# A change to a kernel

A Trainium2 kernel in Tile for eight cores. Each change is traced through the code before it is run; then its result is given, and at the end why.

## The inputs

From the reference program:

~~~python
D_MODEL = 2048
BATCH = 1
SEQ = 256
DEPTH = 1
EPS = 1e-6
D_MIX = D_MODEL
D_CONV = D_MIX // 4
CONV_WIDTH = 31
D_GLA = D_MIX // 2
GLA_HEADS = 4
GLA_DK = D_GLA // 2 // GLA_HEADS
GLA_DV = D_GLA // GLA_HEADS
GLA_KEY = GLA_HEADS * GLA_DK
GLA_RANK = 16
GLA_GATE_NORMALIZER = 16.0
GLA_CHUNK = 64
D_FOX = D_MIX - D_CONV - D_GLA
FOX_HEADS = 4
FOX_DH = D_FOX // FOX_HEADS
FOX_BLOCK = 128
IN_SPLITS = (D_CONV, D_CONV, GLA_KEY, GLA_KEY, D_GLA, D_GLA, GLA_RANK, D_FOX, D_FOX, D_FOX, FOX_HEADS)
D_IN = 2 * D_CONV + 2 * GLA_KEY + 2 * D_GLA + GLA_RANK + 3 * D_FOX + FOX_HEADS
N_GROUPS = 4
EXPERTS_PER_GROUP = 8
D_EXPERT = D_MODEL // 4
TOP_K_INNER = 2
kernel_name = 'hymba_style_conv_gla_fox_hmoe'
_drawn_inputs = setup_float32
def setup_float32(seed: int = 0) -> dict:
    key = jax.random.key(0)
    ks = jax.random.split(key, 24)
    f32 = jnp.float32
    nrm = lambda k, shape, s: jax.random.normal(k, shape, f32) * s
    L = DEPTH
    return {
        'x': nrm(ks[0], (BATCH, SEQ, D_MODEL), 1.0),
        'norm1_g': 1.0 + nrm(ks[1], (L, D_MODEL), 0.02),
        'w_in': nrm(ks[2], (L, D_MODEL, D_IN), D_MODEL ** -0.5),
        'conv_w': nrm(ks[3], (L, CONV_WIDTH, D_CONV), CONV_WIDTH ** -0.5),
        'conv_b': nrm(ks[4], (L, D_CONV), 0.01),
        'conv_ln_g': 1.0 + nrm(ks[5], (L, D_CONV), 0.02),
        'conv_ln_b': nrm(ks[6], (L, D_CONV), 0.01),
        'gla_w2': nrm(ks[7], (L, GLA_RANK, GLA_KEY), GLA_RANK ** -0.5),
        'gla_b2': nrm(ks[8], (L, GLA_KEY), 0.01),
        'gla_norm_g': 1.0 + nrm(ks[9], (L, GLA_DV), 0.02),
        'fox_f_b': 2.0 + nrm(ks[10], (L, FOX_HEADS), 0.5),
        'w_out': nrm(ks[11], (L, D_MIX, D_MODEL), D_MIX ** -0.5),
        'norm2_g': 1.0 + nrm(ks[12], (L, D_MODEL), 0.02),
        'router_group_w': nrm(ks[13], (L, D_MODEL, N_GROUPS), D_MODEL ** -0.5),
        'router_group_b': nrm(ks[14], (L, N_GROUPS), 0.01),
        'router_expert_w': nrm(ks[15], (L, N_GROUPS, D_MODEL, EXPERTS_PER_GROUP), D_MODEL ** -0.5),
        'router_expert_b': nrm(ks[16], (L, N_GROUPS, EXPERTS_PER_GROUP), 0.01),
        'ffn_w_gate': nrm(ks[17], (L, N_GROUPS, EXPERTS_PER_GROUP, D_MODEL, D_EXPERT), D_MODEL ** -0.5),
        'ffn_w_up': nrm(ks[18], (L, N_GROUPS, EXPERTS_PER_GROUP, D_MODEL, D_EXPERT), D_MODEL ** -0.5),
        'ffn_w_down': nrm(ks[19], (L, N_GROUPS, EXPERTS_PER_GROUP, D_EXPERT, D_MODEL), D_EXPERT ** -0.5),
        'final_norm_g': 1.0 + nrm(ks[20], (D_MODEL,), 0.02),
    }
def setup_float32(seed=0):
    import zlib
    import numpy as np
    out = dict(_drawn_inputs(seed))
    spreads = {}
    factors = {'conv_b': 5.547,
     'conv_ln_g': 17.144,
     'conv_ln_b': 34.989,
     'gla_b2': 24.744,
     'gla_norm_g': 13.041,
     'router_group_b': 14.442,
     'router_expert_b': 14.041,
     'final_norm_g': 8.21,
     'fox_f_b': 3.196,
     'norm2_g': 4.461}
    for name, (base, spread) in spreads.items():
        noise = np.random.default_rng([zlib.crc32(name.encode()), seed]).standard_normal(out[name].shape)
        drawn = base * np.exp(spread * noise) if base else spread * noise
        out[name] = __import__('jax').numpy.asarray(drawn.astype(out[name].dtype))
    for name, factor in factors.items():
        out[name] = (out[name] * factor).astype(out[name].dtype)
    return out
def setup_inputs():
    return {k: jnp.asarray(v).astype(jnp.bfloat16) for k, v in setup_float32(0).items()}
~~~

## The kernel

This version passes the check below. Parts that the changes do not touch are left out, as marked.

~~~python
from contextlib import ExitStack
from concourse import mybir
import concourse.bass as bass
F32 = mybir.dt.float32
F16 = mybir.dt.float16
BF = mybir.dt.bfloat16
I32 = mybir.dt.int32
ALU = mybir.AluOpType
ACTF = mybir.ActivationFunctionType
AX = mybir.AxisListType
ET = mybir.EngineType
EPS = 1e-6
GROUPS = [list(range(8))]
ALL8 = ("core_a", "core_b", "hbm")
BIG = 1e30
CAP = 64
NW, NL = 6, 3
OUTSTANDING = 4
def input_shard_spec():
    ex = (None, ("core_a", "core_b"), "hbm", None, None)
    return {"w_out": (None, ALL8, None), "ffn_w_gate": ex, "ffn_w_up": ex, "ffn_w_down": ex}
def kernel(tc, ins, outs):
    nc = tc.nc
    V, A, G, PE, SP = nc.vector, nc.scalar, nc.gpsimd, nc.tensor, nc.sync
    out = outs[0]
    pid = nc.partition_id()
    role = (pid // 2 + 1) // 2
    def ts2(eng, o, i, s1, s2, op0, op1):
        return eng.tensor_scalar(out=o, in0=i, scalar1=s1, scalar2=s2, op0=op0, op1=op1)
    with ExitStack() as st, nc.allow_low_precision(reason="0/1 sums and fp16 values"):
        cst = st.enter_context(tc.sbuf_pool(name="cst", bufs=1))
        wts = st.enter_context(tc.sbuf_pool(name="wts", bufs=NW))
        mid = st.enter_context(tc.sbuf_pool(name="mid", bufs=1))
        psp = st.enter_context(tc.psum_pool(name="psp", bufs=8))
        def bank(dt=F32):
            return psp.tile([128, 512 if dt == F32 else 1024], dt, name="bk", tag="bk")
        compute = {e: role for e in (ET.PE, ET.Activation, ET.DVE, ET.Pool)}
        tc.switch_hint(compute, 3, "role")
        mhalf = cst.tile([128, 2], F32, name="mhalf")
        G.memset(mhalf[:], -0.5)
        def dep(a, b, cls):
            a, b = (getattr(x, "ins", x) for x in (a, b))
            tc.add_manual_dep(a, b.name, mybir.DependencyInfo(cls, mybir.DependencyReason.DATA), reason="order")
        def order_after(a, b):
            dep(a, b, mybir.DependencyClass.NoSync)
        def rsq(o):
            return G.tensor_tensor(out=o, in0=o, in1=mhalf[0:o.shape[0], 0:o.shape[1]], op=ALU.pow)
        early = tc.sbuf_pool(name="early", bufs=1)
        ep = early.__enter__()
        xt = ep.tile([128, 2, 2048], BF, name="xt")
        for i in range(2):
            (A if i else SP).dma_start(out=xt[:, i, :], in_=ins["x"][0, i * 128:(i + 1) * 128, :])
        pa = cst.tile([20, 128], BF, name="pa")
        SP.dma_start(out=pa[0:16, :], in_=ins["norm1_g"][0].rearrange("(k p) -> k p", p=128))
        cwa = ep.tile([31, 512], BF, name="cwa")
        w2a = ep.tile([16, 512], BF, name="w2a")
        pb = cst.tile([30, 128], BF, name="pb")
        fb = cst.tile([1, 4], BF, name="fb")
        def row_params(names, r0):
            for name, n in names:
                SP.dma_start(out=pb[r0:r0 + n, :], in_=ins[name][0].rearrange("(k p) -> k p", p=128))
                r0 += n
        w0 = ep.tile([128, 16, 256], BF, name="w0")
        w1 = ep.tile([128, 16, 256], BF, name="w1")
        w2 = ep.tile([128, 16, 256], BF, name="w2")
        w3 = ep.tile([128, 16, 16], BF, name="w3")
        win = ins["w_in"][0]
        def snap(v, hi):
            return SP.snap(nc.s_assert_within(v, 0, hi, skip_runtime_bounds_check_because="a function of the core index, in range for all 8"))
        def wl(dst, off):
            n = dst.shape[2]
            SP.dma_start(out=dst, in_=win[:, bass.ds(snap(off, 5652 - n), n)].rearrange("(k p) c -> p k c", p=128))
        me = SP.partition_id()
        ph, h2 = snap(me % 2, 1), snap(me // 2, 3)
        rr = snap((h2 + 1) // 2, 2)
# ... lines 76 to 79 left out
        wl(w0[:, :, 128:256], oq + 128 + 384 * gla)
        SP.dma_start(out=cwa[:], in_=ins["conv_w"][0])
        SP.dma_start(out=pa[16:20, :], in_=ins["gla_b2"][0].rearrange("(k p) -> k p", p=128))
        SP.dma_start(out=w2a[:], in_=ins["gla_w2"][0])
        wl(w0[:, :, 0:128], oq)
        row_params((("conv_b", 4), ("conv_ln_g", 4), ("conv_ln_b", 4), ("gla_norm_g", 2)), 0)
        SP.dma_start(out=fb[:], in_=ins["fox_f_b"][:, :])
        b5 = snap(512 + 256 * me, 4096)
        wl(w1[:], b5 + 1024 * rr + 528 * fox)
        row_params((("norm2_g", 16),), 14)
        wl(w2[:], b5 + 2048 * rr - 1008 * fox)
        wo = mid.tile([128, 2, 2048], BF, name="wo", tag="m8", bufs=3)
        SP.dma_start(out=wo[:], in_=ins["w_out"][0].rearrange("(k p) c -> p k c", p=128))
        wrg = cst.tile([128, 4, 16], BF, name="wrg")
        wre = cst.tile([128, 4, 4, 32], BF, name="wre")
        rbb = cst.tile([32, 36], BF, name="rbb")
        g2r = cst.tile([128, 4, 4], BF, name="g2r")
        fgb = cst.tile([128, 512], BF, name="fgb")
# ... lines 98 to 105 left out
        def sdma(o, i):
            d = SP.dma_start(out=o, in_=i)
            if len(hist) >= OUTSTANDING:
                dep(d, hist[-OUTSTANDING], mybir.DependencyClass.Sync)
            hist.append(d)
            if small and len(hist) > 2:
                o, i = small.pop(0)
                SP.dma_start(out=o, in_=i)
        def load_w(t, idx):
            if idx < 8:
                src, c0, width = (wg_d, wu_d)[idx // 4], 0, 512
            else:
                src, c0, width = wd_d, 512 * (idx - 8), 512 if idx < 11 else 256
            step = 1024 // width
            for c in range(0, 512, width):
                for kk in range(4):
                    r0 = 128 * kk + (512 * (idx % 4) if idx < 8 else 0)
                    for e in range(0, 4, step):
                        sdma(t[:, 4 * kk + e:4 * kk + e + step, c:c + width], src[e:e + step, r0:r0 + 128, c0 + c:c0 + c + width].rearrange("e p c -> p e c"))
        W = []
        for idx in range(NW):
            t = wts.tile([128, 16, 512], BF, name="wt", tag="wt")
            load_w(t, idx)
            W.append(t)
        ones = cst.tile([128, 128], F32, name="ones")
        V.memset(ones[:], 1.0)
        mean_w = cst.tile([128, 1], F32, name="mean_w")
        V.memset(mean_w[:], 1.0 / 512)
        idf = cst.tile([128, 128], F32, name="idf")
        G.affine_select(out=idf[:], in_=ones[:], pattern=[[-1, 128]], compare_op=ALU.is_equal, fill=0.0, base=0, channel_multiplier=1)
        idh = cst.tile([128, 128], F16, name="idh")
        V.tensor_copy(idh[:], idf[:])
        idb = cst.tile([128, 128], BF, name="idb")
        V.tensor_copy(idb[:], idf[:])
        pidv = nc.vector.partition_id()
        selx = cst.tile([128, 2, 32], BF, name="selx")
# ... lines 142 to 144 left out
        sel = cst.tile([128, 2, 32], F16, name="sel")
# ... lines 146 to 148 left out
        tj = cst.tile([128, 32], F32, name="tj")
        V.tensor_reduce(out=tj[:], in_=idf[:].rearrange("p (j t) -> p t j", j=4), axis=AX.X, op=ALU.add)
        zt = cst.tile([128, 512], BF, name="zt")
        G.memset(zt[:], 0.0)
        last_pe = [None]
        def keep_warm(n):
            b = bank()
            for _ in range(n):
                d = PE.matmul(b[:], zt[:, 0:128], zt[:], start=True, stop=True)
                if last_pe[0] is not None:
                    order_after(d, last_pe[0])
                last_pe[0] = d
        own = cst.tile([128, 1], F32, name="own")
        V.tensor_reduce(out=own[:], in_=selx[:, 0, :], axis=AX.X, op=ALU.add)
        hT = ep.tile([128, 16, 256], F16, name="hT")
        sq = hT[:].rearrange("p k t -> p (k t)").rearrange("p (i d) -> p i d", i=2)
        ss = cst.tile([128, 2, 2], F32, name="ss")
        rs1 = cst.tile([128, 2], F32, name="rs1")
        dgx = cst.tile([128, 2, 128], F16, name="dgx")
        paf = cst.tile([128, 20], F32, name="paf")
# ... lines 169 to 171 left out
        for i in range(2):
# ... lines 173 to 181 left out
            for k in range(16):
                PE.matmul(bks[k // 2][:, 256 * (k % 2) + 128 * i:256 * (k % 2) + 128 * i + 128], xt[:, i, 128 * k:128 * k + 128], dgx[:, i, :], start=True, stop=True)
        for b in range(8):
            v = bks[b][:].rearrange("p (k t) -> p k t", k=2)
            if b % 2 == 0:
                V.tensor_tensor(out=hT[:, 2 * b:2 * b + 2, :], in0=v, in1=g1f[:, 2 * b:2 * b + 2].unsqueeze(2).to_broadcast([128, 2, 256]), op=ALU.mult)
            else:
                for kk in range(2):
                    A.mul(hT[:, 2 * b + kk, :], v[:, kk, :], g1f[:, 2 * b + kk:2 * b + kk + 1])
        xo = cst.tile([128, 512], BF, name="xo")
        bx = bank()
        for i in range(2):
            for j in range(4):
                PE.matmul(bx[32 * j:32 * j + 32, :], selx[:, i, :], xt[:, i, 512 * j:512 * j + 512], start=(i == 0), stop=(i == 1), tile_position=(0, 32 * j))
        A.copy(xo[:], bx[:])
        pcf = cst.tile([128, 8], F32, name="pcf")
        pbf = cst.tile([128, 30], F32, name="pbf")
        g2f = pbf[:, 14:30]
        def late_params():
            bt = bank(BF)
            PE.transpose(bt[:, 0:30], pb[:], idb[0:30, 0:30])
            V.tensor_copy(pbf[:], bt[:, 0:30])
        ut = cst.tile([128, 128], F32, name="ut")
        G.affine_select(out=ut[:], in_=ones[:], pattern=[[1, 128]], compare_op=ALU.is_gt, fill=0.0, base=0, channel_multiplier=-1)
        iot = cst.tile([128, 2, 4, 32], F16, name="iot")
        G.iota(iot[:], pattern=[[32, 2], [0, 4], [1, 32]], base=0, channel_multiplier=0, allow_small_or_imprecise_dtypes=True)
        rsc = cst.tile([128, 2], F32, name="rsc")
        stt = mid.tile([128, 4], F32, name="stt")
        G.memset(stt[:], 0.0)
        mix = mid.tile([128, 2, 256], F16, name="mix")
        stall = mid.tile([128, 8, 4], F32, name="stall")
        yc = ep.tile([128, 2, 256], F32, name="yc")
        def proj_cm(dst, w, c0, n):
            for k in range(16):
                PE.matmul(dst, w[:, k, c0:c0 + n], hT[:, k, :], start=(k == 0), stop=(k == 15))
        def proj_tm(dst, w):
            for i in range(2):
                for k in range(16):
                    PE.matmul(dst[:, 256 * i:256 * i + 256], hT[:, k, 128 * i:128 * i + 128], w[:, k, :], start=(k == 0), stop=(k == 15))
        def conv_arm():
            with tc.sbuf_pool(name="c1", bufs=1) as c1:
                cwr = c1.tile([31, 256], BF, name="cwr")
                V.tensor_copy(cwr[:], cwa[:, bass.ds((pidv % 2) * 256, 256)])
                cwT = c1.tile([128, 2, 31], BF, name="cwT")
                bt = bank(BF)
                for c in range(2):
                    PE.transpose(bt[:, 32 * c:32 * c + 31], cwr[:, 128 * c:128 * c + 128], idb[0:31, 0:31])
                V.tensor_scalar(out=cwT[:], in0=bt[:, 0:64].rearrange("p (c w) -> p c w", c=2)[:, :, 0:31], scalar1=0.5, scalar2=None, op0=ALU.mult)
                dg = c1.tile([128, 2, 31, 128], BF, name="dg")
                for c in range(2):
                    (V if c == 0 else G).tensor_tensor(out=dg[:, c], in0=idb[:].unsqueeze(1).to_broadcast([128, 31, 128]),
                                                       in1=cwT[:, c].unsqueeze(2).to_broadcast([128, 31, 128]), op=ALU.mult)
                th = c1.tile([128, 2, 256], F32, name="th")
                up = c1.tile([128, 2, 286], F16, name="up")
# ... lines 236 to 247 left out
                ysq = c1.tile([128, 2, 256], F32, name="ysq")
                st0 = c1.tile([128, 4], F32, name="st0")
                bs = [None, None]
                def stats(c):
                    bs[c] = bank()
                    for i in range(2):
                        for s_, src in enumerate((yc, ysq)):
                            last_pe[0] = PE.matmul(bs[c][:, 2 * i + s_:2 * i + s_ + 1], src[:, c, 128 * i:128 * i + 128], mean_w[:], start=True, stop=True)
                for c in range(2):
                    by = bank()
                    for w in range(31):
                        PE.matmul(by[:, 0:256], dg[:, c, w, :], up[:, c, w:w + 256], start=(w == 0), stop=(w == 30))
                        if c == 1 and w == 15:
                            stats(0)
                            V.tensor_copy(st0[:], bs[0][:, 0:4])
# ... lines 263 to 267 left out
        def conv_end():
            with tc.sbuf_pool(name="c2", bufs=1) as c2:
                pch = c2.tile([128, 4], F32, name="pch")
                V.tensor_scalar(out=pch[:], in0=pcf[:, 2:6], scalar1=0.5, scalar2=None, op0=ALU.mult)
                s4 = c2.tile([128, 2, 2], F32, name="s4")
                V.tensor_reduce(out=s4[:].rearrange("p i s -> p (i s)"), in_=stall[:].rearrange("p r f -> p f r"), axis=AX.X, op=ALU.add)
                bb = bank()
                for i in range(2):
                    PE.matmul(bb[:, 128 * i:128 * i + 128], s4[:, i, 0:1].to_broadcast([128, 128]), idf[:], start=True, stop=True)
                keep_warm(2)
                m2 = c2.tile([128, 2], F32, name="m2")
# ... lines 279 to 285 left out
                for i in range(2):
                    PE.matmul(br[:, 128 * i:128 * i + 128], m2[:, i:i + 1].to_broadcast([128, 128]), idf[:], start=True, stop=True)
                keep_warm(8)
                ysg = c2.tile([128, 2, 256], F32, name="ysg")
# ... lines 290 to 296 left out
        def gla_arm():
            with tc.sbuf_pool(name="gl", bufs=1) as gl:
                msk = gl.tile([128, 2, 64], F32, name="msk")
                G.memset(msk[:], 0.0)
                G.affine_select(out=msk[0:64, 0, :], in_=ones[0:64, 0:64], pattern=[[1, 64]], compare_op=ALU.is_ge, fill=0.0, base=0, channel_multiplier=-1)
                G.affine_select(out=msk[64:128, 1, :], in_=ones[64:128, 0:64], pattern=[[1, 64]], compare_op=ALU.is_ge, fill=0.0, base=0, channel_multiplier=-1)
                rst = gl.tile([128, 4, 64], F32, name="rst")
                G.memset(rst[:], 1.0)
# ... lines 305 to 307 left out
                alt = gl.tile([16, 256], F16, name="alt")
# ... lines 309 to 311 left out
                w2g = gl.tile([16, 128], BF, name="w2g")
                V.tensor_copy(w2g[:], w2a[:, bass.ds((pidv + 2) % 4 * 128, 128)])
                V.tensor_copy(pcf[:, 0:1], paf[:, bass.ds(16 + (pidv + 2) % 4, 1)])
                PE.matmul(bz[:, 0:256], w2g[:], alt[:], start=True, stop=True)
                proj_cm(bqk[:, 256:512], w0, 128, 128)
                za = gl.tile([128, 256], F32, name="za")
                zm = gl.tile([128, 256], F32, name="zm")
# ... lines 319 to 323 left out
                cum = gl.tile([128, 4, 64], F32, name="cum")
                V.tensor_tensor_scan(cum[:].rearrange("p n c -> p (n c)"), rst[:].rearrange("p n c -> p (n c)"), zm[:], 0.0, ALU.mult, ALU.add)
                ec = gl.tile([128, 4, 64], F32, name="ec")
                ei = gl.tile([128, 4, 64], F32, name="ei")
                ke = gl.tile([128, 4, 64], F32, name="ke")
# ... lines 329 to 333 left out
                qd = gl.tile([128, 256], F32, name="qd")
                ki = gl.tile([128, 256], F32, name="ki")
                ked = gl.tile([128, 256], F16, name="ked")
# ... lines 337 to 343 left out
                vt = gl.tile([128, 2, 256], F16, name="vt")
# ... lines 345 to 348 left out
                ket = gl.tile([128, 2, 128], F16, name="ket")
                A.copy(ket[:], bk[:, 0:256].rearrange("p (i c) -> p i c", i=2))
                bat = bank()
                for i in range(2):
                    PE.matmul(bat[:, 128 * i:128 * i + 128], ki[:, 128 * i:128 * i + 128], qd[:, 128 * i:128 * i + 128], start=True, stop=True)
                att = gl.tile([128, 2, 128], F16, name="att")
                V.tensor_tensor(out=att[:], in0=bat[:, 0:256].rearrange("p (i c) -> p i c", i=2),
# ... lines 356 to 358 left out
                S = [None]
                for n in range(3):
                    bkv = bank()
                    r = 64 * (n % 2)
                    PE.matmul(bkv[:, 0:256], ket[r:r + 64, n // 2, :], vt[r:r + 64, n // 2, :], start=True, stop=True)
                    s = gl.tile([128, 256], F32, name=f"s{n}")
                    if n == 0:
                        V.tensor_copy(s[:], bkv[:, 0:256])
                    else:
                        V.scalar_tensor_tensor(out=s[:], in0=S[n][:], scalar=ec[:, n, 63:64], in1=bkv[:, 0:256], op0=ALU.mult, op1=ALU.add)
                    S.append(s)
                th = gl.tile([128, 2, 256], F32, name="th")
                gs = gl.tile([128, 2, 256], F32, name="gs")
# ... lines 372 to 375 left out
                osq = gl.tile([128, 2, 256], F32, name="osq")
                bo = [bank(), bank()]
                bss = bank()
                for c in range(2):
                    for i in range(2):
                        o0 = 128 * i
                        PE.matmul(bo[c][:, o0:o0 + 128], vt[:, i, 128 * c:128 * c + 128], att[:, i, :], start=True, stop=True)
                        for b in range(2):
                            n = 2 * i + b
                            if n == 0:
                                continue
                            PE.matmul(bo[c][:, o0 + 64 * b:o0 + 64 * b + 64], S[n][:, 128 * c:128 * c + 128], qd[:, 64 * n:64 * n + 64],
                                      start=False, stop=True, skip_group_check=True)
                    V.scalar_tensor_tensor(out=mix[:, c], in0=gs[:, c], scalar=pbf[:, 12 + c:13 + c], in1=bo[c][:, 0:256], op0=ALU.mult, op1=ALU.mult)
                    A.activation(osq[:, c], bo[c][:, 0:256], ACTF.Square, scale=1.0 / 16)
# ... lines 391 to 395 left out
        def fox_arm():
            with tc.sbuf_pool(name="fx", bufs=1) as fx:
                one2 = fx.tile([2, 256], F32, name="one2")
                G.memset(one2[:], 1.0)
                one1 = fx.tile([1, 256], F16, name="one1")
                G.memset(one1[:], 1.0)
                hsel = fx.tile([2, 2, 128], F32, name="hsel")
                V.tensor_copy(hsel[:], idf[0:2, 0:2].unsqueeze(2).to_broadcast([2, 2, 128]))
                mneg = fx.tile([128, 128], BF, name="mneg")
                G.memset(mneg[:], 0.0)
                G.affine_select(out=mneg[:], in_=mneg[:], pattern=[[-1, 128]], compare_op=ALU.is_ge, fill=-BIG, base=0, channel_multiplier=1)
                bq, bkk, bvv = bank(), bank(), bank()
                for c in (1, 0):
                    proj_cm(bq[:, 256 * c:256 * c + 256], w0, 128 * c, 128)
                fb2 = fx.tile([1, 2], BF, name="fb2")
# ... lines 411 to 415 left out
                fa = fx.tile([2, 256], F32, name="fa")
                fm = fx.tile([2, 256], F32, name="fm")
# ... lines 418 to 422 left out
                nF = fx.tile([2, 256], F32, name="nF")
                V.tensor_tensor_scan(nF[:], one2[:], fm[:], 0.0, ALU.mult, ALU.add)
                qT = fx.tile([128, 2, 256], F16, name="qT")
# ... lines 426 to 428 left out
                kT = fx.tile([128, 2, 256], F16, name="kT")
# ... lines 430 to 443 left out
                for i in range(2):
                    n = 128 * (i + 1)
                    for h in range(2):
                        mx = fx.tile([128, 1], F32, name=f"mx{h}{i}")
                        V.tensor_reduce(out=mx[:], in_=scs[h, i], axis=AX.X, op=ALU.max, negate=True)
                        pe_ = fx.tile([128, 256], F32, name=f"pe{h}{i}")
                        sm = fx.tile([128, 1], F32, name=f"sm{h}{i}")
                        A.activation(pe_[:, 0:n], scs[h, i], ACTF.Exp, bias=mx[:], accum_out=sm[:])
                        V.reciprocal(sm[:], sm[:])
                        p_ = fx.tile([128, 256], F16, name=f"ph{h}{i}")
                        V.tensor_scalar(out=p_[:, 0:n], in0=pe_[:, 0:n], scalar1=sm[:], scalar2=None, op0=ALU.mult)
                        phs[h, i] = p_
                vt = fx.tile([128, 2, 256], F16, name="vt")
# ... lines 457 to 465 left out
                pT = fx.tile([128, 6, 128], F16, name="pT")
# ... lines 467 to 474 left out
        wr = cst.tile([128, 16, 36], F32, name="wr")
        def router_weights(after):
            g2q = g2r[:].rearrange("p j c -> p (j c)")
            srcs = [(0, 4, wrg[:])] + [(4 + 8 * g, 8, wre[:, g]) for g in range(4)]
            for c, n, src in srcs:
                d = G.tensor_tensor(out=wr[:, :, c:c + n], in0=src.rearrange("p j (c e) -> p (j c) e", c=4), in1=g2q.unsqueeze(2).to_broadcast([128, 16, n]), op=ALU.mult)
                dep(d, after, mybir.DependencyClass.Sync)
        part = mid.tile([128, 4, 2, 512], F16, name="part", tag="m8", bufs=3)
        recv = mid.tile([128, 4, 2, 512], F16, name="recv", tag="m8", bufs=3)
        with tc.collective(replica_groups=GROUPS, shared_outs=[stall[:], recv[:]], sems=3, stream="st") as cc:
            def stats_exchange():
                inc = cc.remote_dma_broadcast_einops(stall[:], stt[:], remote_sem=cc.sems[0], repeat="R p f -> S p R f")
                cc.wait_inc(cc.sems[0], inc, acquire=[stall[:]])
            def project_out(scaled):
                for half in range(2):
                    for j in (2 * half, 2 * half + 1):
                        for i in range(2):
                            b = bank()
                            for kt in range(2):
                                PE.matmul(b[:], mix[:, kt, 128 * i:128 * i + 128], wo[:, kt, 512 * j:512 * j + 512], start=(kt == 0), stop=(kt == 1))
                            if i == 0 and scaled:
                                last_v = V.tensor_scalar(out=part[:, j, i, :], in0=b[:], scalar1=rsc[:, 0:1], scalar2=None, op0=ALU.mult)
                            elif i == 0:
                                last_v = V.tensor_copy(part[:, j, i, :], b[:])
                            elif scaled:
                                A.mul(part[:, j, i, :], b[:], rsc[:, 1:2])
                            else:
                                A.copy(part[:, j, i, :], b[:])
                    fl = lambda t: t[:, 2 * half:2 * half + 2].rearrange("p j i f -> p (j i f)")
                    inc = cc.remote_dma_broadcast_einops(fl(recv), fl(part), remote_sem=cc.sems[1 + half], rearrange="R (S a) x -> S (R a) x", sizes=dict(a=16))
                    cc.wait_inc(cc.sems[1 + half], inc, acquire=[recv[:, 2 * half:2 * half + 2]])
                router_weights(last_v)
            for r in tc.Switch(compute, 3, hint="role"):
                if r == 0:
                    conv_arm()
                    stats_exchange()
                    conv_end()
                else:
                    stats_exchange()
                    (gla_arm if r == 1 else fox_arm)()
                project_out(r == 1)
        early.__exit__(None, None, None)
        def alltoall(dst, src, stream):
            with tc.collective(replica_groups=GROUPS, shared_outs=[dst], sems=1, stream=stream) as cc:
                inc = cc.remote_dma_broadcast_einops(dst, src, remote_sem=cc.sems[0], rearrange="R (S a) x -> S (R a) x", sizes=dict(a=16))
                cc.wait_inc(cc.sems[0], inc, acquire=[dst])
        def allgather(dst, src, stream):
            with tc.collective(replica_groups=GROUPS, shared_outs=[dst], sems=1, stream=stream) as cc:
                inc = cc.remote_dma_broadcast_einops(dst, src, remote_sem=cc.sems[0], repeat="R (i a) d -> S (R a) i d", sizes=dict(a=16))
                cc.wait_inc(cc.sems[0], inc, acquire=[dst])
        keep_warm(16)
        late = st.enter_context(tc.sbuf_pool(name="late", bufs=1, reuse_waits="tile"))
        for idx in range(NW, NW + NL):
            t = late.tile([128, 16, 512], BF, name=f"wl{idx}")
            load_w(t, idx)
            W.append(t)
        x1f = late.tile([128, 512], F32, name="x1f")
        x1h = late.tile([128, 512], F16, name="x1h")
        xT = late.tile([128, 4, 128], F32, name="xT")
        scr = xT[:].rearrange("p c t -> p (c t)")
        ssj = late.tile([128, 1], F32, name="ssj")
        b = bank()
        for j in range(4):
            PE.matmul(b[32 * j:32 * j + 32, :], idb[:, 32 * j:32 * j + 32], xo[:], start=True, stop=False, tile_position=(0, 32 * j))
        for half in range(2):
            for i in range(2):
                for j in (2 * half, 2 * half + 1):
                    PE.matmul(b[32 * j:32 * j + 32, :], sel[:, i, :], recv[:, j, i, :], start=False, stop=(i == 1), tile_position=(0, 32 * j))
        keep_warm(5)
        V.tensor_copy(x1f[:], b[:])
        A.copy(x1h[:], b[:])
        A.activation(scr, b[:], ACTF.Square, scale=2048 ** -0.5, accum_out=ssj[:])
        rx = mid.tile([128, 8, 512], F16, name="rx", tag="m8", bufs=3)
        def gather_rows(dst, src, stream):
            with tc.collective(replica_groups=GROUPS, shared_outs=[dst], sems=1, stream=stream) as cc:
                inc = cc.remote_dma_broadcast_einops(dst, src, remote_sem=cc.sems[0], repeat="R (q a) f -> S (R a) q f", sizes=dict(a=16))
                cc.wait_inc(cc.sems[0], inc, acquire=[dst])
        gather_rows(rx[:], x1h[:], "ag")
        NM = 40
        meta = late.tile([32, NM], F32, name="meta")
        G.memset(meta[:], 0.0)
        for h in range(2):
            bt = bank()
            for c in range(2):
                PE.transpose(bt[:, 128 * c:128 * c + 128], x1f[:, 2 * h + c::4], idf[:])
            (A.copy if h else V.tensor_copy)(xT[:, 2 * h:2 * h + 2], bt[:, 0:256].rearrange("p (k t) -> p k t", k=2))
        bl = bank()
        PE.matmul(bl[0:32, 36:37], tj[:], ssj[:], start=True, stop=True)
        rstd = meta[:, 36:37]
        ts2(V, rstd, bl[0:32, 36:37], EPS, None, ALU.add, ALU.bypass)
# ... lines 565 to 569 left out
        lj = late.tile([128, 36], F32, name="lj")
        V.tensor_copy(lj[:], bl[:, 0:36])
        bl = bank()
        PE.matmul(bl[0:32, 0:36], tj[:], lj[:], start=True, stop=True)
        keep_warm(26)
        lg = late.tile([32, 36], F32, name="lg")
        V.scalar_tensor_tensor(out=lg[:], in0=bl[0:32, 0:36], scalar=rstd, in1=rbb[:], op0=ALU.mult, op1=ALU.add)
        sm = late.tile([32, 16], F32, name="smr")
        V.tensor_reduce(out=sm[:, 0:1], in_=lg[:, 0:4], axis=AX.X, op=ALU.max)
        gp = late.tile([32, 4], F32, name="gp")
        ts2(V, gp[:], lg[:, 0:4], sm[:, 0:1], -BIG, ALU.is_lt, ALU.mult)
        ge = late.tile([32, 4], F32, name="ge")
        ts2(V, sm[:, 5:6], sm[:, 0:1], -1.0, None, ALU.mult, ALU.bypass)
        A.activation(ge[:], lg[:, 0:4], ACTF.Exp, bias=sm[:, 5:6], accum_out=sm[:, 1:2])
        el = late.tile([32, 4, 8], F32, name="el")
        V.tensor_tensor(out=el[:], in0=lg[:, 4:36].rearrange("p (g e) -> p g e", g=4), in1=gp[:].unsqueeze(2).to_broadcast([32, 4, 8]), op=ALU.add)
        elf = el[:].rearrange("p g e -> p (g e)")
        t8 = late.tile([32, 8], F32, name="t8")
        V.max(t8[:], elf)
        ts2(V, sm[:, 2:3], t8[:, 0:1], -1.0, None, ALU.mult, ALU.bypass)
        ee = late.tile([32, 32], F32, name="ee")
# ... lines 591 to 596 left out
        rm = late.tile([128, 2, NM], F32, name="rm")
        allgather(rm[:], meta[:], "agm")
        cw = late.tile([128, 2, 4], F32, name="cw")
        mk = late.tile([128, 2, 4], F32, name="mk")
        V.tensor_scalar(out=mk[:], in0=rm[:, :, bass.ds(pidv * 4, 4)], scalar1=0.0, scalar2=None, op0=ALU.is_gt)
        bp = bank()
        PE.matmul(bp[:, 0:8], ut[:], mk[:].rearrange("p i e -> p (i e)"), start=True, stop=True)
        PE.matmul(bp[:, 4:8], ones[:], mk[:, 0, :], start=False, stop=True, skip_group_check=True)
        V.tensor_copy(cw[:], rm[:, :, bass.ds(pidv * 4, 4)])
        bc = bank()
        PE.matmul(bc[0:1, 0:8], ones[:, 0:1], mk[:].rearrange("p i e -> p (i e)"), start=True, stop=True)
        pos = late.tile([128, 2, 4], F32, name="pos")
        ts2(V, pos[:], mk[:], -1024.0, 1024.0, ALU.mult, ALU.add)
        V.tensor_tensor(out=pos[:], in0=pos[:], in1=bp[:, 0:8].rearrange("p (i e) -> p i e", i=2), op=ALU.add)
        oh = late.tile([128, 2, 2, 4, 32], F16, name="oh")
        ohr = late.tile([128, 2, 256], F16, name="ohr")
        for i in range(2):
            V.tensor_tensor(out=oh[:, i], in0=iot[:], in1=pos[:, i, :].unsqueeze(1).unsqueeze(3).to_broadcast([128, 2, 4, 32]), op=ALU.is_equal)
            V.tensor_scalar(out=ohr[:, i, :], in0=oh[:, i].rearrange("p a e s -> p (a e s)"), scalar1=rm[:, i, 36:37], scalar2=None, op0=ALU.mult)
        xg = part[:].rearrange("p j i f -> p (j i f)").rearrange("p (k n) -> p k n", k=16)
        for q in range(8):
# ... lines 618 to 622 left out
            if q % 2 == 0:
                V.tensor_tensor(out=xg[:, 2 * q:2 * q + 2, :], in0=b[:].rearrange("p (k n) -> p k n", k=2),
                                in1=g2f[:, 2 * q:2 * q + 2].unsqueeze(2).to_broadcast([128, 2, 256]), op=ALU.mult)
            else:
                for kk in range(2):
                    A.mul(xg[:, 2 * q + kk, :], b[:, 256 * kk:256 * kk + 256], g2f[:, 2 * q + kk:2 * q + kk + 1])
        cmx = late.tile([1, 6], F32, name="cmx")
        cov = late.tile([1, 1], I32, name="cov")
        V.tensor_reduce(out=cmx[:, 0:4], in_=bc[0:1, 0:8].rearrange("p (i e) -> p e i", i=2), axis=AX.X, op=ALU.add)
        V.tensor_reduce(out=cmx[:, 4:5], in_=cmx[:, 0:4], axis=AX.X, op=ALU.max)
        V.tensor_scalar(out=cov[:], in0=cmx[:, 4:5], scalar1=float(CAP), scalar2=None, op0=ALU.is_gt)
        ov_engines = (ET.PE, ET.Activation, ET.DVE, ET.Pool, ET.SP)
        over = nc.values_load(cov[0:1, 0:1], engines=list(ov_engines), min_val=0, max_val=1)
        for i in range(2):
            V.tensor_tensor(out=oh[:, i], in0=oh[:, i], in1=cw[:, i, :].unsqueeze(1).unsqueeze(3).to_broadcast([128, 2, 4, 32]), op=ALU.mult)
        ohT = late.tile([128, 2, 2, 128], F16, name="ohT")
# ... lines 639 to 648 left out
        for idx in range(NW + NL, 12):
            t = wts.tile([128, 16, 512], BF, name="wt", tag="wt")
            load_w(t, idx)
            W.append(t)
        bt = bank(F16)
        for p in range(2):
            for i in range(2):
                PE.transpose(bt[:, 256 * p + 128 * i:256 * p + 128 * i + 128], oh[:, i, p].rearrange("t e s -> t (e s)"), idh[:])
        V.tensor_copy(ohT[:].rearrange("q p i t -> q (p i t)"), bt[:, 0:512])
        hT = late.tile([128, 2, 4, 128], F16, name="hTe")
        bt = bank(F16)
        for p in range(2):
            sg = tmp.tile([128, 512], F32, name="sg", tag="sg")
            A.activation(sg[:], bg[p][:], ACTF.Silu)
            h = tmp.tile([128, 512], F16, name="hh", tag="hh")
            V.tensor_tensor(out=h[:], in0=sg[:], in1=bu[p][:], op=ALU.mult)
            for fc in range(4):
                PE.transpose(bt[:, 512 * p + 128 * fc:512 * p + 128 * fc + 128], h[:, 128 * fc:128 * fc + 128], idh[:])
            keep_warm(4 if p == 0 else 2)
            (A.copy if p else V.tensor_copy)(hT[:, p].rearrange("f c s -> f (c s)"), bt[:, 512 * p:512 * p + 512])
        def overflow():
            with tc.sbuf_pool(name="ovp", bufs=1) as op:
                xa = recv[:].rearrange("p j i f -> p (j i f)").rearrange("p (k t) -> p k t", k=16)
                ha = part[:].rearrange("p j i f -> p (j i f)").rearrange("p (m t) -> p m t", m=16)
                dg = op.tile([128, 2, 128], F16, name="dg")
                cwo = op.tile([128, 2, 4], F16, name="cwo")
                mo = op.tile([128, 2, 4], F32, name="mo")
                V.tensor_scalar(out=mo[:], in0=pos[:], scalar1=float(CAP), scalar2=None, op0=ALU.is_ge)
                V.tensor_tensor(out=cwo[:], in0=mo[:], in1=cw[:], op=ALU.mult)
                for i in range(2):
                    V.tensor_scalar(out=dg[:, i, :], in0=idh[:], scalar1=rm[:, i, 36:37], scalar2=None, op0=ALU.mult)
                for k in range(16):
                    b = bank()
                    for i in range(2):
                        PE.matmul(b[:, 128 * i:128 * i + 128], rx[:, 2 * (k // 4) + i, 128 * (k % 4):128 * (k % 4) + 128], dg[:, i, :], start=True, stop=True)
                    V.tensor_scalar(out=xa[:, k, :], in0=b[:, 0:256], scalar1=g2f[:, k:k + 1], scalar2=None, op0=ALU.mult)
                for e in range(4):
                    bcw = bank()
                    for i in range(2):
                        PE.matmul(bcw[:, 128 * i:128 * i + 128], cwo[:, i, e:e + 1].to_broadcast([128, 128]), idh[:], start=True, stop=True)
                    cb = op.tile([128, 256], F32, name="cb", tag="cb")
                    V.tensor_copy(cb[:], bcw[:, 0:256])
                    acc = []
                    for src in (wg_d, wu_d):
                        bb = [bank() for _ in range(2)]
                        for half in range(2):
                            for fc in range(2):
                                for kq in range(4):
                                    wp = tmp.tile([128, 4, 128], BF, name="wp", tag="hh")
                                    f0 = 256 * half + 128 * fc
                                    G.dma_start(out=wp[:], in_=src[e].rearrange("(k p) c -> p k c", p=128)[:, 4 * kq:4 * kq + 4, f0:f0 + 128])
                                    for kk in range(4):
                                        k = 4 * kq + kk
                                        PE.matmul(bb[half][:, 256 * fc:256 * fc + 256], wp[:, kk, :], xa[:, k, :], start=(k == 0), stop=(k == 15))
                        acc.append(bb)
                    for half in range(2):
                        so = tmp.tile([128, 2, 256], F32, name="so", tag="sg")
                        A.activation(so[:], acc[0][half][:].rearrange("p (c t) -> p c t", c=2), ACTF.Silu)
                        V.tensor_tensor(out=so[:], in0=so[:], in1=cb[:].unsqueeze(1).to_broadcast([128, 2, 256]), op=ALU.mult)
                        V.tensor_tensor(out=ha[:, 4 * e + 2 * half:4 * e + 2 * half + 2, :], in0=so[:], in1=acc[1][half][:].rearrange("p (c t) -> p c t", c=2), op=ALU.mult)
                for j in range(4):
                    bb = [bank() for _ in range(2)]
                    for m in range(16):
                        wp = tmp.tile([128, 512], BF, name="wq", tag="hh")
                        G.dma_start(out=wp[:], in_=wd_d[m // 4][128 * (m % 4):128 * (m % 4) + 128, 512 * j:512 * j + 512])
                        for i in range(2):
                            PE.matmul(bb[i][:], ha[:, m, 128 * i:128 * i + 128], wp[:], start=(m == 0), stop=(m == 15))
                    for i in range(2):
                        r = rx[:, 2 * j + i, :]
                        V.scalar_tensor_tensor(out=r, in0=r, scalar=own[:], in1=bb[i][:], op0=ALU.mult, op1=ALU.add)
        zall = wts.tile([128, 8, 512], F16, name="zall", tag="wt")
        rf = late.tile([32, 2], F32, name="rf")
        rfa = late.tile([128, 2, 1], F32, name="rfa")
        late_w = late.tile([1, 1], BF, name="late_w")
        ss2 = late.tile([128, 2], F32, name="ss2")
        G.memset(ss2[:], 0.0)
        junk = late.tile([128, 2, 1], F32, name="junk")
        ccs = []
        def send(dst, src, n, **pattern):
            cc = ccs[0]
            inc = cc.remote_dma_broadcast_einops(dst, src, remote_sem=cc.sems[n], sizes=dict(a=16), **pattern)
            cc.wait_inc(cc.sems[n], inc, acquire=[dst])
        chunks = [(0, 0, 512), (1, 0, 512), (2, 0, 512), (3, 0, 256), (3, 256, 256)]
        def gather_chunk(js, n):
            send(zall[:, 2 * js[0]:2 * js[-1] + 2, :], x1h[32 * js[0]:32 * js[-1] + 32, :], n, repeat="R (q a) d -> S (R a) q d")
        def reduce_chunk(js, c0, w):
            bz = bank()
            r, c = slice(32 * js[0], 32 * js[-1] + 32), slice(c0, c0 + w)
            for i in range(2):
                for j in js:
                    PE.matmul(bz[32 * j:32 * j + 32, 0:w], sel[:, i, :], recv[:, j, i, c], start=(i == 0), stop=(i == 1), tile_position=(0, 32 * j))
            ops = [lambda: A.activation(scr[r, c], bz[r, 0:w], ACTF.Square, scale=2048 ** -0.5, accum_out=ss2[r, c0 // 256:c0 // 256 + 1]),
                   lambda: V.tensor_tensor(out=x1h[r, c], in0=bz[r, 0:w], in1=fgb[r, c], op=ALU.mult)]
            for op in ops[::-1] if js[0] == 0 else ops:
                op()
        def finish():
            send(junk[:], ss2[0:32, 0:1], 8, repeat="R (i a) d -> S (R a) i d")
            for n, (j, c0, w) in enumerate(chunks):
                c = slice(c0, c0 + w)
                last = n == len(chunks) - 1
                by = [bank(), bank()]
                for fc in range(4):
                    for p in range(2):
                        for e in range(4):
                            PE.matmul(by[p][32 * e:32 * e + 32, 0:w], hT[:, p, fc, 32 * e:32 * e + 32], W[8 + j][:, 4 * fc + e, c],
                                      start=(fc == 0), stop=(fc == 3), tile_position=(0, 32 * e))
                ys = []
                for p in range(2):
                    y = tmp.tile([128, 512], F16, name="ysb", tag=f"ysb{p}")
                    (V.tensor_copy if p and last else A.copy)(y[:, 0:w], by[p][:, 0:w])
                    ys.append(y)
                for i in range(2):
                    b = bank()
                    r = rx[:, 2 * j + i, c]
                    on_act = last and i == 1
                    if on_act:
                        PE.matmul(b[:, 0:w], idh[:], r, start=True, stop=False)
                    for p in range(2):
                        PE.matmul(b[:, 0:w], ohT[:, p, i, :], ys[p][:, 0:w], start=(p == 0 and not on_act), stop=(p == 1))
                    if on_act:
                        A.copy(part[:, j, i, c], b[:, 0:w])
                    else:
                        V.tensor_tensor(out=part[:, j, i, c], in0=b[:, 0:w], in1=r, op=ALU.add)
                if n == 0:
                    G.tensor_copy(late_w[:], W[11][0:1, 7, 256:257])
                if n == 1:
                    flat = lambda t: t[:, 0:2].rearrange("p j i f -> p (j i f)")
                    send(flat(recv), flat(part), 0, rearrange="R (S a) x -> S (R a) x")
                elif n > 1:
                    send(recv[:, j, :, c], part[:, j, :, c], n - 1, rearrange="R (S a) i f -> S (R a) i f")
            for js in ((0, 1), (2,)):
                reduce_chunk(js, 0, 512)
                gather_chunk(js, 4 + js[0] // 2)
            reduce_chunk((3,), 0, 256)
            reduce_chunk((3,), 256, 256)
            bl = bank()
            for n in range(2):
                PE.matmul(bl[0:32, 0:1], tj[:], ss2[:, n:n + 1], start=(n == 0), stop=(n == 1))
            ts2(V, rf[:, 0:1], bl[0:32, 0:1], EPS, None, ALU.add, ALU.bypass)
            send(rfa[:], rf[:, 0:1], 6, repeat="R (i a) d -> S (R a) i d")
            gather_chunk((3,), 7)
            rsq(rfa[:, :, 0])
            fo = part[:].bitcast(BF)
            for i in range(2):
                for h in range(2):
                    src, dst = zall[:, 4 * h + i:4 * h + 4:2, :], fo[:, 2 * h:2 * h + 2, i]
                    if i and h:
                        A.mul(dst, src, rfa[:, i])
                    else:
                        V.tensor_scalar(out=dst, in0=src, scalar1=rfa[:, i], scalar2=None, op0=ALU.mult)
                    (A if h else SP).dma_start(out=out[0, 128 * i:128 * i + 128, 1024 * h:1024 * h + 1024].rearrange("p (j f) -> p j f", j=2), in_=dst)
        with tc.collective(replica_groups=GROUPS, shared_outs=[recv[:], zall[:], rfa[:], junk[:]], sems=9, stream="fin") as cc:
            ccs.append(cc)
            for r in tc.Switch({e: over for e in ov_engines}, 2):
                if r == 0:
                    V.tensor_scalar(out=rx[:], in0=rx[:], scalar1=own[:], scalar2=None, op0=ALU.mult)
                else:
                    overflow()
                finish()
~~~

## The check

Each version is built for the chip and then run in the instruction-level simulator with its race detector on. The run must end, and the outputs must be finite and agree with the reference within bounds. A version can fail by a data race, a semaphore race, a deadlock, NaN or inf, wrong values, a read of memory that it has not written, or a refusal by the build. The simulator fills memory that was never written with NaN and refuses most reads of bytes that still belong to an earlier tile. Tile gives a tile its slot at its first write; tiles of one tag take their slots in the order in which the code first writes them, while other ready work may be reordered; a deadlock over slots is found when the kernel is built. The race detector takes semaphore waits and drains, with what follows from them, as order. Queue order serves between TensorE's matmuls and transposes, except in the row-tile case below; on another engine it does not order a compute instruction's write after an earlier compute instruction's read, whatever the distance. It also counts as data races, when nothing orders them, two engines on one PSUM bank and 32-partition quadrant, reads included; two matmuls from different row tiles of one tiling mode into one bank and quadrant; and two Pool instructions in which different Q7 cores both read or both write the same 16 partitions, the cores being counted from each operand's start partition. A wait on an engine's compute instruction covers its earlier compute instructions. Most reads of SBUF or PSUM bytes last written under another tensor's name are refused, padding included.

## Change 1, to the kernel above

~~~diff
--- before.py
+++ after.py
@@ -13,7 +13,7 @@
 GROUPS = [list(range(8))]
 ALL8 = ("core_a", "core_b", "hbm")
 BIG = 1e30
-CAP = 64
+CAP = 32
 NW, NL = 6, 3
 OUTSTANDING = 4
 def input_shard_spec():
@@ -204,7 +204,7 @@
         ut = cst.tile([128, 128], F32, name="ut")
         G.affine_select(out=ut[:], in_=ones[:], pattern=[[1, 128]], compare_op=ALU.is_gt, fill=0.0, base=0, channel_multiplier=-1)
         iot = cst.tile([128, 2, 4, 32], F16, name="iot")
-        G.iota(iot[:], pattern=[[32, 2], [0, 4], [1, 32]], base=0, channel_multiplier=0, allow_small_or_imprecise_dtypes=True)
+        G.iota(iot[:], pattern=[[2000, 2], [0, 4], [1, 32]], base=0, channel_multiplier=0, allow_small_or_imprecise_dtypes=True)
         rsc = cst.tile([128, 2], F32, name="rsc")
         stt = mid.tile([128, 4], F32, name="stt")
         G.memset(stt[:], 0.0)
@@ -668,7 +668,6 @@
             (A.copy if p else V.tensor_copy)(hT[:, p].rearrange("f c s -> f (c s)"), bt[:, 512 * p:512 * p + 512])
         def overflow():
             with tc.sbuf_pool(name="ovp", bufs=1) as op:
-                xa = recv[:].rearrange("p j i f -> p (j i f)").rearrange("p (k t) -> p k t", k=16)
                 ha = part[:].rearrange("p j i f -> p (j i f)").rearrange("p (m t) -> p m t", m=16)
                 dg = op.tile([128, 2, 128], F16, name="dg")
                 cwo = op.tile([128, 2, 4], F16, name="cwo")
@@ -716,6 +715,7 @@
                     for i in range(2):
                         r = rx[:, 2 * j + i, :]
                         V.scalar_tensor_tensor(out=r, in0=r, scalar=own[:], in1=bb[i][:], op0=ALU.mult, op1=ALU.add)
+        xa = wts.tile([128, 16, 256], F16, name="xa", tag="wt")
         zall = wts.tile([128, 8, 512], F16, name="zall", tag="wt")
         rf = late.tile([32, 2], F32, name="rf")
         rfa = late.tile([128, 2, 1], F32, name="rfa")
@@ -789,14 +789,14 @@
             gather_chunk((3,), 7)
             rsq(rfa[:, :, 0])
             fo = part[:].bitcast(BF)
-            for i in range(2):
-                for h in range(2):
-                    src, dst = zall[:, 4 * h + i:4 * h + 4:2, :], fo[:, 2 * h:2 * h + 2, i]
-                    if i and h:
+            for j in range(4):
+                for i in range(2):
+                    src, dst = zall[:, 2 * j + i, :], fo[:, j, i, :]
+                    if i and j % 2:
                         A.mul(dst, src, rfa[:, i])
                     else:
                         V.tensor_scalar(out=dst, in0=src, scalar1=rfa[:, i], scalar2=None, op0=ALU.mult)
-                    (A if h else SP).dma_start(out=out[0, 128 * i:128 * i + 128, 1024 * h:1024 * h + 1024].rearrange("p (j f) -> p j f", j=2), in_=dst)
+                    (A if i else SP).dma_start(out=out[0, 128 * i:128 * i + 128, 512 * j:512 * j + 512], in_=dst)
         with tc.collective(replica_groups=GROUPS, shared_outs=[recv[:], zall[:], rfa[:], junk[:]], sems=9, stream="fin") as cc:
             ccs.append(cc)
             for r in tc.Switch({e: over for e in ov_engines}, 2):
~~~

### Trace

1. Hunks in order.
 - `CAP` goes from 64 to 32. It is used in `cov` and in the `mo` mask of `overflow()`.
 - The iota becomes `[[2000, 2], [0, 4], [1, 32]]`, filling `iot` (fp16, [128,2,4,32]).
 - `xa` as a view of `recv` is removed from `overflow()`.
 - `xa` becomes a [128,16,256] fp16 tile in `wts`, tag `wt` (6 slots), before `zall`.
 - The final scaling and stores loop over `j` and `i`: `zall[:, 2*j+i, :]`, `fo[:, j, i, :]`, and eight output DMAs.

2. The iota. With a=0 the values are 0..31; with a=1 they are 2000..2031. All are below 2048, so fp16 holds them exactly. `pos` is `mk * -1024 + 1024` plus the prefix from `bp`. A chosen token gets a prefix of 0..255, an unchosen one 1024 to 1279 at most. Can 2000 match anything? No, so `oh[:, :, 1]` is all zeros and only positions 0..31 find a slot. Each expert has one set of 32 slots, which is what `CAP = 32` says.

3. Zero slots downstream. The p=1 columns of `ohr` are zero. The gate and up matmuls are left out, but `h = silu(bg) * bu` on zero columns is 0. `hT[:, 1]`, `ys[1]` and the `ohT[:, 1]` rows are then finite zeros, so no garbage enters.

4. The limit and the mask. `ut` is 1 where column exceeds partition, a strict prefix; `ones` times `mk[:, 0, :]` adds the first half's count to i=1. `cov` is 1 when a count exceeds 32. The 33rd token has `pos` 32, so `mo` with `is_ge` 32 picks exactly the tokens that `oh` missed. Unchosen tokens also pass `mo`; their exclusion depends on `cw` being 0, and `mk` is `rm > 0` over the same columns, so with nonnegative weights the product is zero. The left-out lines 591 to 596 form those weights.

5. Does `overflow()` now run? The mean count is 512/32 = 16 per expert, but the routing is skewed, for `conv_ln_g` near 17 gives the mixer output a part common to all tokens. A count over 32 on some core is plausible, so the branch must be right by itself, and some cores may take r=1 while others take r=0.

6. `overflow()` by hand, input side. For k=0, `rx[:, 0+i, 0:128]` against `dg[:, i]` (diagonal of `rm[:, i, 36]`) gives [feature, token] scaled by rstd; `g2f[:, 0:1]` scales the rows. For k=6 it reads `rx[:, 2+i, 256:384]`, features 768..895, which is 128*6. For k=15 it reads `rx[:, 6+i, 384:512]`. All 16 rows of 256 columns of `xa` are written before the first read, under that name.

7. Gate and up. `wp` holds four 128-row blocks; for half 0, fc 0, k runs 0..15 with `start` at k=0, and fc 1 starts only after fc 0 has ended, in the other 256 columns of the same bank. The Trainium skill's PSUM page says `first_mm` clears bits but leaves data, so the finished columns survive. `acc` holds four banks and `bcw` a fifth, under 8. `cb` is `cwo[t]` repeated on all partitions. `ha` index 4e+2*half+fc fits `wd_d[m // 4]` rows 128*(m % 4).

8. Down side. For j=0..3, `bb[i]` accumulates m=0..15, and `rx = rx*own + bb` updates [token, 512]. The r=0 branch applies `own` alone, so both leave the residual once on the owning core. The two `bb` chains use separate banks. The values come out right.

9. `xa` out of `recv`. A core in r=0 can reach `send(flat(recv), ...)` while another is still in `overflow()`. `recv` is in `shared_outs`, and remote writes could land on it. After the change nothing in `overflow()` touches `recv`; `ha` lies in `part`, which is only a local source of sends. That possible clash is removed, not introduced.

10. Slots of `wt`. W0..W5 take the six slots; W9, W10, W11 reuse three. Two more tiles remain, `zall` and `xa`, and three old weights (of W3..W5) stand before them. All of those are gate or up weights, idx below 8, whose readers are the matmuls that fill `bg` and `bu`. Branch r=0 is traced first, so `zall` is first written there, and `xa` later in r=1; or the collective's entry places `zall`. Either order leaves a free slot without waiting for the other tile. Could W11 be displaced while `finish()` reads it? No: a further tile that found no free slot could not take W11's before W11's last use, and only two exist for the old three slots. No slot cycle appears. Sizes: 16*256*2 = 8192 bytes for `xa`, under the 16384 of a weight, so the pool does not grow.

11. `xa` against peers. `zall` is in `shared_outs` and may be written remotely; it has its own slot, separate from `xa` since both are live at once in the r=1 arm. `xa` is written by VectorE from PSUM and read by TensorE, all tracked by Tile, with the write waiting on the old weight's release.

12. Cores in different branches. Both branches call the same `finish()` with the same sends and `cc.sems` numbers, 0..8. An overflowing core only sends later, and its peers wait. Its matmuls and G DMAs depend on no peer, so no cycle closes.

13. The `part` reuse in r=1. `xg` is read by the earlier gate and up matmuls, then `ha` overwrites it, then `finish()` writes it after the last down matmuls. All are accesses of one tile in program order for Tile's dependency tracking.

14. Final stores. Formerly h=1, i=1 read q = 5 and 7, features 1024..2047, to `fo[:, 2:4, 1]`. Now j=2, i=1 reads q=5 to columns 1024..1535, and j=3, i=1 reads q=7 to 1536..2047. `gather_chunk` writes q = 2j, 2j+1 for every j, so all eight are covered. Shapes are [128,512] on both sides; `rfa[:, i]` is [128,1]. The engine choice `i and j % 2` sends j=1 and j=3 with i=1 to ScalarE. Each DMA reads bytes that V or A wrote under `part`, with a Tile wait, and the eight output rectangles are disjoint. Each overwrite of `part` follows the send that reads the same bytes through tracked accesses.

15. Weighing. No fault was found. The riskiest new access is the write of `xa` into a recycled `wt` slot in only one branch; it is closed by `xa = wts.tile(..., tag="wt")` having an old gate or up weight's slot of its own beside `zall`. What remains is the overflow branch probably running on some cores, whose arithmetic checks out in steps 6 to 8. The forecast is a pass.

Verdict before the run: it passes the check (chance of passing: 77 in 100).

### Result

The version passed the check.

## Why change 1 passed

A near version failed with a data race:

~~~text
concourse.bass_interp.WorkerRaceCondition: Worker process crashed during simulation: 3 (exit code 1), 4 (exit code 1), 8 (exit code 1)
Worker 3 raised bass_rust.RaceCondition: Multi-core race on recv_419: prior op issued by core 2, current op issued by core 4 (detected on core 2)
WRITE(recv_419) without proper synchronization with prior op READ(recv_419) which is core 2 PE instruction #2245, but this WRITE is only synchronized with core 2 PE instructions through #879.
[cut]
~~~

From that version to this one:

~~~diff
--- before.py
+++ after.py
@@ -669,5 +669,4 @@
         def overflow():
             with tc.sbuf_pool(name="ovp", bufs=1) as op:
-                xa = recv[:].rearrange("p j i f -> p (j i f)").rearrange("p (k t) -> p k t", k=16)
                 ha = part[:].rearrange("p j i f -> p (j i f)").rearrange("p (m t) -> p m t", m=16)
                 dg = op.tile([128, 2, 128], F16, name="dg")
@@ -717,4 +716,5 @@
                         r = rx[:, 2 * j + i, :]
                         V.scalar_tensor_tensor(out=r, in0=r, scalar=own[:], in1=bb[i][:], op0=ALU.mult, op1=ALU.add)
+        xa = wts.tile([128, 16, 256], F16, name="xa", tag="wt")
         zall = wts.tile([128, 8, 512], F16, name="zall", tag="wt")
         rf = late.tile([32, 2], F32, name="rf")
@@ -790,12 +790,12 @@
             rsq(rfa[:, :, 0])
             fo = part[:].bitcast(BF)
-            for i in range(2):
-                for h in range(2):
-                    src, dst = zall[:, 4 * h + i:4 * h + 4:2, :], fo[:, 2 * h:2 * h + 2, i]
-                    if i and h:
+            for j in range(4):
+                for i in range(2):
+                    src, dst = zall[:, 2 * j + i, :], fo[:, j, i, :]
+                    if i and j % 2:
                         A.mul(dst, src, rfa[:, i])
                     else:
                         V.tensor_scalar(out=dst, in0=src, scalar1=rfa[:, i], scalar2=None, op0=ALU.mult)
-                    (A if h else SP).dma_start(out=out[0, 128 * i:128 * i + 128, 1024 * h:1024 * h + 1024].rearrange("p (j f) -> p j f", j=2), in_=dst)
+                    (A if i else SP).dma_start(out=out[0, 128 * i:128 * i + 128, 512 * j:512 * j + 512], in_=dst)
         with tc.collective(replica_groups=GROUPS, shared_outs=[recv[:], zall[:], rfa[:], junk[:]], sems=9, stream="fin") as cc:
             ccs.append(cc)
~~~

The place most likely to break is `overflow()` borrowing memory that peers write. With `CAP = 32` it runs on core 2, since `cov` selects it only when one of a core's experts has more than 32 tokens.

`recv` is in `shared_outs` of the "fin" collective, so a peer already in `finish()` may push `part` into it. By default `cc.wait_inc` executes nothing: this core's later reads and writes of `dst` wait for the count, and it makes no peer wait for core 2's earlier reads.

In the near version `xa` was a view of `recv`, read by the gate and up matmuls inside the arm. The message fits: core 4's WRITE is ordered after core 2's PE only through #879, yet PE #2245 READs `recv`. The message names no line, but of the lines that differ only the `xa` view lets TensorE read `recv`, and without it the version passed, so #2245 is a matmul that reads `xa`.

`xa = wts.tile([128, 16, 256], F16, name="xa", tag="wt")` gives those reads private bytes, absent from `shared_outs`. `ha` lies in `part`, only a source of this core's sends. The rule comes from the code and the message; the Trainium skill calls unsynchronised access to the same memory a hazard. In the kernel before the change the view also stood; `cov` at `CAP = 64` likely kept the arm untaken.

On a chip. No chip run of this version is shown, and a pass in the simulator leaves that open.

The trace in hindsight. Step 9 decided it: "nothing in `overflow()` touches `recv`". Step 12 is false in "depend on no peer": the overflow matmuls read `rx` and use `rm`, both filled by peers through `gather_rows` and `allgather`; those pushes precede the Switch, so no cycle follows.

Steps 3, 4, 10 and 13 lean on left-out lines: the gate and up matmuls, the weights of `cw`. Steps 10 and 11 guess at when `zall` gets its slot. Step 5's cause for the skew was a guess; the near message shows the overflow branch taken on core 2, and the routing code is the same in both versions. The pass settles the doubts over slots and over that branch's values.

To carry over. When a lower threshold makes a rarely taken arm run on some cores, check whether that arm uses as scratch any buffer in the open collective's `shared_outs`: a peer in the other arm may already be writing it.
